# A change to a kernel

A Trainium2 kernel in raw Bass for eight cores. Each change is traced through the code before it is run; then its result is given, and at the end why.

## The reference

~~~python
import math
import jax, jax.numpy as jnp
from jax import lax
import numpy as np
D_MODEL = 1024
BATCH = 8
SEQ = 2048
DEPTH = 1
ATTN_WIDTH = 512
HEAD_DIM = 64
N_DIFF_HEADS = ATTN_WIDTH // (2 * HEAD_DIM)
CONV_WIDTH = 512
CONV_KERNEL = 31
N_BUCKETS = 32
MAX_DISTANCE = 128
Q_BLOCK = 128
LN_EPS = 1e-5
DEEPNORM_ALPHA = (2.0 * DEPTH) ** 0.25
DEEPNORM_BETA = (8.0 * DEPTH) ** -0.25
D_IN = 4 * ATTN_WIDTH + 3 * CONV_WIDTH + 2 * D_MODEL
SPLITS = (ATTN_WIDTH, 2 * ATTN_WIDTH, 3 * ATTN_WIDTH, 4 * ATTN_WIDTH,
          4 * ATTN_WIDTH + 2 * CONV_WIDTH, 4 * ATTN_WIDTH + 3 * CONV_WIDTH)
kernel_name = "hybrid_diffattn_conformer_gated_deepnorm"
def layer_norm(x, g, b):
    xf = x.astype(jnp.float32)
    mu = xf.mean(-1, keepdims=True)
    var = jnp.square(xf - mu).mean(-1, keepdims=True)
    return ((xf - mu) * lax.rsqrt(var + LN_EPS) * g + b).astype(x.dtype)
def rms_norm(x, g):
    xf = x.astype(jnp.float32)
    return (xf * lax.rsqrt(jnp.mean(xf * xf, -1, keepdims=True) + LN_EPS) * g).astype(x.dtype)
def t5_causal_bucket(q_pos, k_pos):
    n = jnp.maximum(q_pos[:, None] - k_pos[None, :], 0)
    max_exact = N_BUCKETS // 2
    nf = jnp.maximum(n, 1).astype(jnp.float32)
    large = max_exact + (jnp.log(nf / max_exact) / math.log(MAX_DISTANCE / max_exact)
                         * (N_BUCKETS - max_exact)).astype(jnp.int32)
    large = jnp.minimum(large, N_BUCKETS - 1)
    return jnp.where(n < max_exact, n, large)
def diff_attention(q, k, v, lam, rel_bias):
    B, S = q.shape[0], q.shape[1]
    nblk = S // Q_BLOCK
    scale = HEAD_DIM ** -0.5
    qb = q.reshape(B, nblk, Q_BLOCK, N_DIFF_HEADS, 2, HEAD_DIM).transpose(1, 0, 2, 3, 4, 5)
    k_pos = jnp.arange(S)
    def block(args):
        i, q_i = args
        q_pos = i * Q_BLOCK + jnp.arange(Q_BLOCK)
        s = jnp.einsum('bqhcd,bkhcd->bhcqk', q_i, k).astype(jnp.float32) * scale
        bias = rel_bias.astype(jnp.float32)[t5_causal_bucket(q_pos, k_pos)]
        bias = bias.transpose(2, 0, 1)[None, :, None]
        mask = k_pos[None, :] <= q_pos[:, None]
        s = jnp.where(mask, s + bias, -1e30)
        p = jax.nn.softmax(s, axis=-1)
        p = p[:, :, 0] - lam * p[:, :, 1]
        return jnp.einsum('bhqk,bkhe->bqhe', p.astype(v.dtype), v)
    o = lax.map(block, (jnp.arange(nblk), qb))
    return o.transpose(1, 0, 2, 3, 4).reshape(B, S, N_DIFF_HEADS, 2 * HEAD_DIM)
def causal_depthwise_conv(u, w, b):
    y = lax.conv_general_dilated(u, w[:, None, :], window_strides=(1,),
                                 padding=[(CONV_KERNEL - 1, 0)],
                                 dimension_numbers=('NWC', 'WIO', 'NWC'),
                                 feature_group_count=u.shape[-1])
    return y + b
def setup_inputs(seed: int = 0) -> dict:
    key = jax.random.key(seed)
    ks = jax.random.split(key, 16)
    f32 = jnp.float32
    x = jax.random.normal(ks[0], (BATCH, SEQ, D_MODEL), f32)
    w_in = jax.random.normal(ks[1], (DEPTH, D_MODEL, D_IN), f32) * D_MODEL ** -0.5
    col_scale = jnp.ones((D_IN,), f32).at[2 * ATTN_WIDTH:3 * ATTN_WIDTH].set(DEEPNORM_BETA)
    w_in = w_in * col_scale
    lambda_qk = jax.random.normal(ks[2], (DEPTH, 4, HEAD_DIM), f32) * 0.1
    subln_w = 1.0 + 0.02 * jax.random.normal(ks[3], (DEPTH, 2 * HEAD_DIM), f32)
    w_attn_proj = jax.random.normal(ks[4], (DEPTH, ATTN_WIDTH, D_MODEL), f32) * ATTN_WIDTH ** -0.5 * DEEPNORM_BETA
    conv_w = jax.random.normal(ks[5], (DEPTH, CONV_KERNEL, CONV_WIDTH), f32) * CONV_KERNEL ** -0.5
    conv_b = 0.02 * jax.random.normal(ks[6], (DEPTH, CONV_WIDTH), f32)
    conv_ln_g = 1.0 + 0.02 * jax.random.normal(ks[7], (DEPTH, CONV_WIDTH), f32)
    conv_ln_b = 0.02 * jax.random.normal(ks[8], (DEPTH, CONV_WIDTH), f32)
    w_conv_proj = jax.random.normal(ks[9], (DEPTH, CONV_WIDTH, D_MODEL), f32) * CONV_WIDTH ** -0.5 * DEEPNORM_BETA
    b_conv_proj = 0.02 * jax.random.normal(ks[10], (DEPTH, D_MODEL), f32)
    w_out = jax.random.normal(ks[11], (DEPTH, D_MODEL, D_MODEL), f32) * D_MODEL ** -0.5 * DEEPNORM_BETA
    post_ln_g = 1.0 + 0.02 * jax.random.normal(ks[12], (DEPTH, D_MODEL), f32)
    post_ln_b = 0.02 * jax.random.normal(ks[13], (DEPTH, D_MODEL), f32)
    rel_bias = 0.5 * jax.random.normal(ks[14], (N_BUCKETS, N_DIFF_HEADS), f32)
    return {"x": x, "w_in": w_in, "lambda_qk": lambda_qk, "subln_w": subln_w,
            "w_attn_proj": w_attn_proj, "conv_w": conv_w, "conv_b": conv_b,
            "conv_ln_g": conv_ln_g, "conv_ln_b": conv_ln_b, "w_conv_proj": w_conv_proj,
            "b_conv_proj": b_conv_proj, "w_out": w_out, "post_ln_g": post_ln_g,
            "post_ln_b": post_ln_b, "rel_bias": rel_bias}
def reference(x, w_in, lambda_qk, subln_w, w_attn_proj, conv_w, conv_b, conv_ln_g, conv_ln_b,
              w_conv_proj, b_conv_proj, w_out, post_ln_g, post_ln_b, rel_bias):
    B, S, _ = x.shape
    h = x
    for l in range(DEPTH):
        lambda_init = 0.8 - 0.6 * math.exp(-0.3 * l)
        proj = h @ w_in[l]
        q, k, v, g_attn, glu, g_conv, gates = jnp.split(proj, SPLITS, axis=-1)
        lq = lambda_qk[l].astype(jnp.float32)
        lam = jnp.exp(jnp.sum(lq[0] * lq[1])) - jnp.exp(jnp.sum(lq[2] * lq[3])) + lambda_init
        q = q.reshape(B, S, N_DIFF_HEADS, 2, HEAD_DIM)
        k = k.reshape(B, S, N_DIFF_HEADS, 2, HEAD_DIM)
        v = v.reshape(B, S, N_DIFF_HEADS, 2 * HEAD_DIM)
        o = diff_attention(q, k, v, lam, rel_bias)
        o = rms_norm(o, subln_w[l]) * (1.0 - lambda_init)
        o = o.reshape(B, S, ATTN_WIDTH) * jax.nn.silu(g_attn)
        y_attn = o @ w_attn_proj[l]
        a, bgate = jnp.split(glu, 2, axis=-1)
        u = a * jax.nn.sigmoid(bgate)
        u = causal_depthwise_conv(u, conv_w[l], conv_b[l])
        u = layer_norm(u, conv_ln_g[l], conv_ln_b[l])
        u = jax.nn.silu(u) * jax.nn.silu(g_conv)
        y_conv = u @ w_conv_proj[l] + b_conv_proj[l]
        gate_attn, gate_conv = jnp.split(gates, 2, axis=-1)
        merged = jax.nn.sigmoid(gate_attn) * y_attn + jax.nn.sigmoid(gate_conv) * y_conv
        out = merged @ w_out[l]
        h = layer_norm(DEEPNORM_ALPHA * h + out, post_ln_g[l], post_ln_b[l])
    return h
~~~

## The kernel

This version passes the check below. Parts that the changes do not touch are left out, as marked.

~~~python
import math
from contextlib import ExitStack
import numpy as np
import concourse.bass as bass
import concourse.mybir as mybir
from concourse.ap import AP
from concourse.bass_utils import run_bass_kernel_spmd
F32 = mybir.dt.float32
BF16 = mybir.dt.bfloat16
AF = mybir.ActivationFunctionType
ALU = mybir.AluOpType
N_CORES = 8
# ... lines 13 to 16 left out
LN_EPS = 1e-5
# ... lines 18 to 21 left out
class _Op:
    __slots__ = ("eng", "fn", "deps", "dma", "signal", "sem_key", "sig_val", "prev_ring")
# ... lines 24 to 26 left out
        self.dma = dma
# ... lines 28 to 32 left out
class Sched:
# ... lines 34 to 42 left out
    def add(self, eng, fn, reads=(), writes=(), banks=(), dma=False, after=()):
# ... lines 44 to 127 left out
    def emit(self):
        nc = self.nc
        with ExitStack() as es:
# ... lines 131 to 153 left out
            def run(ename):
                def body(eng):
                    waited = {}
                    for op in self.q[ename]:
# ... lines 158 to 170 left out
                        if op.dma:
                            ins.then_inc(sems[op.sem_key], 16)
                        elif op.signal:
                            ins.then_inc(sems[op.sem_key], 1)
# ... lines 175 to 195 left out
    def alloc(self, name, shape, dtype):
        esz = 2 if dtype == BF16 else 4
        size = esz
        for s in shape[1:]:
            size *= s
        size = (size + 31) // 32 * 32
        assert self.p + size <= self.end, (name, self.p, size, self.end)
        self.n += 1
        t = self.nc.alloc_sbuf_tensor_at("%s_%d" % (name, self.n), list(shape), dtype, offset=self.p)
        self.p += size
        return t
    def alloc_at(self, name, shape, dtype, offset):
        self.n += 1
        return self.nc.alloc_sbuf_tensor_at("%s_%d" % (name, self.n), list(shape), dtype, offset=offset)
# ... lines 210 to 232 left out
def host_prep(inputs, T, D):
    KC = D // 128
# ... lines 235 to 265 left out
def build(T=SEQ, D=D_MODEL):
    KC = D // 128
    NTB = T // 128
    NTT = T // 512
# ... lines 270 to 272 left out
    dt_in = lambda name, shape: nc.dram_tensor(name, list(shape), F32, kind="ExternalInput").ap()
# ... lines 274 to 276 left out
    wv_d = dt_in("w_v", [128, KC, 512])
    wab_d = dt_in("w_ab", [4, 128, KC, 256])
    wgc_d = dt_in("w_gc", [128, KC, 512])
# ... lines 280 to 296 left out
    S = Sched(nc)
    A = Arena(nc, 16512, 229344)
    pdd = [nc.alloc_psum_tensor("pd%d" % i, [128, 1024], F32) for i in range(4)]
    ps = [pdd[k // 2][:, (k % 2) * 512:(k % 2) * 512 + 512] for k in range(8)]
    pd = [pdd[2], pdd[3]]
    psb = [p.bitcast(BF16) for p in ps]
    def B(i):
        return ("ps", i)
    xT = A.alloc("xT", [128, KC, T], BF16)
    oaT = A.alloc("oaT", [128, 4, T], BF16)
    upad = A.alloc("upad", [128, 4, T + 32], BF16)
    ucT = upad
    ident = A.alloc("ident", [128, 128], BF16)
# ... lines 310 to 317 left out
    convb = A.alloc("convb", [128, 4], F32)
    clng = A.alloc("clng", [128, 4], F32)
    clnb = A.alloc("clnb", [128, 4], F32)
    hg = A.alloc("hg", [128, 4], F32)
    hb = A.alloc("hb", [128, 4], F32)
    qg = A.alloc("qg", [128, 4], F32)
    qb = A.alloc("qb", [128, 4], F32)
    bcp = A.alloc("bcp", [128, KC], F32)
    wh_off = A.p
    wh = [A.alloc("wh", [128, KC, 384], BF16) for _ in range(2)]
    wv_off = A.p
    wv = A.alloc("wv", [128, KC, 512], BF16)
    wab_off = A.p
    wab = [A.alloc("wab", [128, KC, 256], BF16) for _ in range(2)]
    w4_off = A.p
    w4 = A.alloc("w4", [128, 16, NQ, 32], BF16)
    late_off = A.p
    UW = 540
    NU4 = 2
    u4 = [A.alloc("u4", [128, 4, UW], BF16) for _ in range(NU4)]
    qT = [A.alloc("qT", [128, T], BF16) for _ in range(2)]
# ... lines 339 to 345 stand in the diff
    var_sb = A.alloc("var_sb", [128, 512], F32)
    rstd_c = A.alloc("rstd_c", [128, 512], F32)
    NTH = 3
    th = [A.alloc("th", [128, 512], F32) for _ in range(NTH)]
    NPT = 4
    pT2 = [A.alloc("pT", [128, 2, 512], BF16) for _ in range(NPT)]
    BT8 = A.alloc("BT8", [128, 4, 2, 128], BF16)
# ... lines 353 to 362 left out
    NSGA = 4
    sga = [A.alloc("sga", [128, 512], F32) for _ in range(NSGA)]
    end_att = A.p
    A.p = ycf_off
# ... lines 367 to 374 left out
    A.p = end_att
    table_keys = ["lamt", "lamp0", "lamp1", "relb", "relb1", "ohs"] + [("lhsg", h) for h in range(4)] + \
                 [("btf", i) for i in range(2)] + [("grep", i) for i in range(2)] + [("gfar", i) for i in range(2)]
    def load_wh(h, k=None):
        s = h % 2
        if k is None:
            S.add("pool", lambda e: e.dma_start(out=wh[s][:, :, :], in_=wh_d[h]), writes=[("wh", s)] + [("whc", s, kk) for kk in range(4)], dma=True)
        else:
            S.add("pool", lambda e: e.dma_start(out=wh[s][:, 2 * k:2 * k + 2, :], in_=wh_d[h][:, 2 * k:2 * k + 2, :]),
                  writes=[("whc", s, k)], dma=True)
    def wh_keys(h):
        return [("wh", h % 2)] + [("whc", h % 2, k) for k in range(4)]
    def load_wab(m):
        S.add("pool", lambda e: e.dma_start(out=wab[m % 2][:, :, :], in_=wab_d[m]), writes=[("wab", m % 2)], dma=True)
    def load_xT(t, k=None):
        if k is None:
            S.add("pool", lambda e: e.dma_start(out=xT[:, :, t * 512:(t + 1) * 512], in_=xt_d[t]), writes=[("xT", t)], dma=True)
        else:
            S.add("pool", lambda e: e.dma_start(out=xT[:, 2 * k:2 * k + 2, t * 512:(t + 1) * 512], in_=xt_d[t][:, 2 * k:2 * k + 2, :]),
                  writes=[("xTc", k)], dma=True)
    def xT_keys(t):
        return [("xT", t)] + ([("xTc", k) for k in range(4)] if t == 0 else [])
    S.add("dve", lambda e: e.memset(identf[:, :], 1.0), writes=["identf"])
# ... lines 398 to 412 stand in the diff
             (convw, convw_d, "convw"), (convb, convb_d, "convb"), (clng, clng_d, "clng"), (clnb, clnb_d, "clnb"),
             (bcp, bcp_d, "bcp")]
    for tt, src, key in small:
        if len(tt.shape) == 3:
            S.add("sp", (lambda tt=tt, src=src: lambda e: e.dma_start(out=tt[:, :, :], in_=src[:, :, :]))(), writes=[key], dma=True)
        else:
            S.add("sp", (lambda tt=tt, src=src: lambda e: e.dma_start(out=tt[:, :], in_=src))(), writes=[key], dma=True)
    S.add("dve", lambda e: e.tensor_copy(ident[:, :], identf[:, :]), reads=["identf"], writes=["ident"])
# ... lines 421 to 444 left out
    S.add("act", lambda e: e.activation(out=lams[:, 2:4], in_=lams[:, 0:2], func=AF.Exp), reads=["lams0", "lams1"],
          writes=["lams2"])
    S.add("dve", lambda e: e.scalar_tensor_tensor(out=neglam[:, :], in0=lams[:, 3:4], scalar=-LAMBDA_INIT, in1=lams[:, 2:3],
                                                  op0=ALU.add, op1=ALU.subtract), reads=["lams2"], writes=["neglam"])
    def late_tables():
        S.add("dve", lambda e: e.tensor_scalar(out=convw[:, :, :], in0=convw[:, :, :], scalar1=0.5, scalar2=None, op0=ALU.mult),
              reads=["convw"], writes=["convw"])
        S.add("dve", lambda e: e.tensor_tensor(out=w4[:, :, :, :].rearrange("p g q c -> p (g q) c"),
                                               in0=eye32[:, :].unsqueeze(1).to_broadcast([128, 16 * NQ, 32]),
                                               in1=convw[:, :, :].rearrange("p g q -> p (g q)").unsqueeze(2).to_broadcast([128, 16 * NQ, 32]),
                                               op=ALU.mult),
              reads=[("eye32", q) for q in range(4)] + ["convw"], writes=["w4"])
# ... lines 457 to 462 stand in the diff
        return "act" if evac_rr[0] % 2 == 0 else "dve"
    def copy_on(eng, out, in_):
        if eng == "act":
            return lambda e: e.copy(out=out, in_=in_)
        return lambda e: e.tensor_copy(out, in_)
    def mm_fm(w, c0, t, bank, keys):
        def mm(e):
            ins = None
            for c in range(KC):
                ins = e.matmul(ps[bank][:, :], w[:, c, c0:c0 + 128], xT[:, c, t * 512:(t + 1) * 512],
                               start=(c == 0), stop=(c == KC - 1))
            return ins
        S.add("pe", mm, reads=keys + xT_keys(t), banks=[B(bank)])
    def sink_qk(buf, key, h, t, bank, eng):
        S.add(eng, copy_on(eng, buf[h % 2][:, t * 512:(t + 1) * 512], ps[bank][:, :]), writes=[(key, h % 2, t)], banks=[B(bank)])
    def qk_unit(which, h, t, bank, eng):
        mm_fm(wh[h % 2], 0 if which == "qT" else 128, t, bank, wh_keys(h))
        sink_qk(qT if which == "qT" else kT, which, h, t, bank, eng)
    pcount = [0]
    def rot_bank():
        pcount[0] += 1
        return 4 + (pcount[0] - 1) % 4
    def v_unit(n):
        bank = rot_bank()
        def mm(e):
            ins = None
# ... lines 489 to 495 stand in the diff
    bt8_pending = []
    def flush_bt8():
        while bt8_pending:
            bt8_pending.pop(0)()
    def g_step(h):
        gb = 2 + h % 2
        flush_bt8()
        S.add("pe", lambda e: e.matmul(ps[gb][:, 0:384], lhsg[h][:, :], ohs[:, :], start=True, stop=True),
              reads=[("lhsg", h), "ohs"], banks=[B(gb)])
        S.add("dve", lambda e: e.tensor_copy(grep[h % 2][:, 383:384], ps[gb][:, 382:383]), writes=[("gfar", h % 2)], banks=[B(gb)])
        S.add("dve", lambda e: e.tensor_scalar(out=grep[h % 2][:, 0:383], in0=ps[gb][:, 0:383], scalar1=grep[h % 2][:, 383:384], scalar2=None,
                                               op0=ALU.subtract), reads=[("gfar", h % 2)], writes=[("grep", h % 2)], banks=[B(gb)])
        S.add("sp", lambda e: e.dma_start(out=gscr.ap()[h * 128:(h + 1) * 128, :], in_=grep[h % 2][:, :]),
              reads=[("grep", h % 2), ("gfar", h % 2)], writes=[("gscr", h)], dma=True)
        for dist in range(2):
            src = AP(gscr, h * 128 * 384 + dist * 128 + 127, [[383, 128], [1, 128]])
            S.add("sp", (lambda src=src, dist=dist: lambda e: e.dma_start(out=btf[dist][:, :], in_=src))(), reads=[("gscr", h)],
                  writes=[("btf", dist)], dma=True)
            bt8_pending.append((lambda dist=dist: lambda: S.add(
                "dve", lambda e: e.tensor_scalar(out=BT8[:, h, dist, :], in0=btf[dist][:, :], scalar1=8.0, scalar2=None, op0=ALU.mult),
                reads=[("btf", dist)], writes=[("BT8", h, dist)]))())
    for k in range(4):
# ... lines 518 to 541 stand in the diff
        return (thc[0] - 1) % NTH
    sgac = {}
    def ga_unit(h, t):
        s = len(sgac) % NSGA
        sgac[(h, t)] = s
# ... lines 547 to 567 stand in the diff
        sl = u4c[0] % NU4
        u4c[0] += 1
        u4slot[(t, cc)] = sl
        for gl in range(4):
            for sh in range(4):
                w = UW if sh < 3 else UW - 1
                S.add("sp", lambda e, gl=gl, sh=sh, w=w: e.dma_start(
                    out=u4[sl][32 * sh:32 * sh + 32, gl, 0:w],
                    in_=upad[32 * gl:32 * gl + 32, cc, t * 512 + sh:t * 512 + sh + w]),
                    reads=["upad0"] + [("u", cc, tt) for tt in range(max(0, t - 1), t + 1)],
                    writes=[("u4", sl, gl, sh)], dma=True)
    conv_order = [(t, cc) for t in range(NTT) for cc in range(4)]
    def conv_unit(t, cc):
        sl = u4slot[(t, cc)]
        def cv(e):
            ins = None
            for q in range(NQ):
                for gl in range(4):
                    ins = e.matmul(ps[FB][32 * gl:32 * gl + 32, :], w4[:, 4 * cc + gl, q, :],
# ... lines 587 to 597 stand in the diff
    def mean_unit(t):
        def stats(e):
            ins = None
            for cc in range(4):
                ins = e.matmul(ps[FB][:, :], onesdiv[:, :], ybf[:, cc, :], start=(cc == 0), stop=(cc == 3))
# ... lines 603 to 647 stand in the diff
    wcp = A.alloc_at("wcp", [128, 4, D], BF16, w4_off)
# ... lines 649 to 662 stand in the diff
        out = []
        for t in range(NTT):
# ... lines 665 to 680 stand in the diff
        out = []
        na, nb = len(a), len(b)
        i = j = 0
        while i < na or j < nb:
            if j >= nb or (i < na and i * nb <= j * na):
                out.append(a[i])
                i += 1
            else:
                out.append(b[j])
                j += 1
        return out
    def chain(*fs):
# ... lines 693 to 719 stand in the diff
        return ACCB[a // 3], (a % 3) * 130, (a % 3 == 0)
    def emit_scores(i):
        h, t, j = steps[i]
        r = j - 4 * t if j >= 4 * t else 0
        c0 = r * 128
        ncol = 512 - c0
        sb = [4 + (i % 2) * 2, 5 + (i % 2) * 2]
        hs = h % 2
        def sc(e):
            ins = None
            for c in range(2):
                pr = slice(c * 64, (c + 1) * 64)
                ins = e.matmul(ps[sb[c]][:, 0:ncol], kT[hs][pr, j * 128:(j + 1) * 128],
                               qT[hs][pr, t * 512 + c0:(t + 1) * 512], start=True, stop=True)
            for c in range(2):
                for dist in range(2):
                    qb_ = j + dist
                    if qb_ < 4 * t or qb_ >= 4 * t + 4:
                        continue
                    off = (qb_ - 4 * t) * 128 - c0
# ... lines 740 to 746 stand in the diff
        pdv = pd[i % 2][:, :].rearrange("p (c n) -> p c n", c=2)
        S.add("act", lambda e: e.activation(out=pT2[pi][:, :, 0:ncol], in_=pdv[:, :, 0:ncol], func=AF.Exp, scale=SCALE),
              writes=[("pT", pi)], banks=[B(sb[0]), B(sb[1])])
        info[i] = (r, c0, pi)
    def emit_pv(i):
        h, t, j = steps[i]
        r, c0, pi = info.pop(i)
        def pv(e):
            ins = None
            for c in range(2):
                for rr in range(r, 4):
                    bank, col, first = acc_loc(c, rr)
                    ins = e.matmul(ps[bank][:, col:col + 130], pT2[pi][:, c, rr * 128 - c0:(rr + 1) * 128 - c0],
                                   vaug[:, j, h, :], start=(j == 0 and first), stop=(j == 4 * t + rr), skip_group_check=True)
# ... lines 761 to 764 left out
    def tile_epilogue(h, t):
# ... lines 766 to 769 left out
        for bi, bank in enumerate(ACCB):
# ... lines 771 to 801 left out
        chunks.append(c_rstd)
        chunks.extend([None, None])
        for rr in range(4):
            def c_fin(rr=rr):
                S.add("dve", lambda e: e.scalar_tensor_tensor(out=oab[tb][:, rr, :], in0=od[ob][:, rr, :], scalar=rstd[ob][:, rr:rr + 1],
                                                              in1=subw8[:, :], op0=ALU.mult, op1=ALU.mult),
                      reads=[("rstd", ob), ("od", ob, rr), "subw8"], writes=[("oab", tb, rr)])
            chunks.append(c_fin)
        def c_tr():
            def tro(e):
                ins = None
                for rr in range(4):
                    ins = e.transpose(psb[FB][:, rr * 128:(rr + 1) * 128], oab[tb][:, rr, :], ident[:, :])
                return ins
            S.add("pe", tro, reads=[("oab", tb, rr) for rr in range(4)] + ["ident"], banks=[B(FB)])
            s = sgac[(h, t)]
            S.add("dve", lambda e: e.tensor_tensor(out=oaT[:, h, t * 512:(t + 1) * 512], in0=psb[FB][:, 0:512], in1=sga[s][:, :], op=ALU.mult),
                  reads=[("sga", s)], writes=[("oaT", h, t)], banks=[B(FB)])
        deferred_tr.append((cur_step[0] + 7, c_tr))
        pending.append(chunks)
    def drain(k):
        while k > 0 and pending:
            ch = pending[0]
            f = ch.pop(0)
            if f is not None:
                f()
            k -= 1
            if not ch:
                pending.pop(0)
    def cost(i):
# ... lines 832 to 837 stand in the diff
        if i < len(steps):
            h = steps[i][0]
            if i % per_head == 0:
                for g in range(h):
                    while groups[g]:
                        groups[g].pop(0)()
                total = sum(cost(n) for n in range(i, i + per_head))
                n_units = len(groups[h])
# ... lines 846 to 868 stand in the diff
        S.emit()
        return nc
    wg.extend([A.alloc("wg", [128, KC, 256], BF16) for _ in range(5, KC)])
    wout = A.alloc("wout", [128, KC, D], BF16)
    lng_bc = A.alloc("lng", [128, D], F32)
# ... lines 874 to 888 left out
    for tt, src, key in ((lng_bc, plg_d.partition_broadcast(128), "lng"), (lnb_bc, plb_d.partition_broadcast(128), "lnb")):
# ... lines 890 to 905 left out
    def merge_unit(m, t):
# ... lines 907 to 909 left out
        def mmC(e):
            ins = None
            for c in range(KC):
                ins = e.matmul(ps[bk[0]][:, :], wg[m][:, c, 0:128], xT[:, c, tok], start=(c == 0), stop=(c == KC - 1))
            for c in range(KC):
                ins = e.matmul(ps[bk[1]][:, :], wg[m][:, c, 128:256], xT[:, c, tok], start=(c == 0), stop=(c == KC - 1))
            for c in range(4):
                ins = e.matmul(ps[bk[2]][:, :], wap[:, c, m * 128:(m + 1) * 128], oaT[:, c, tok], start=(c == 0), stop=(c == 3))
            for c in range(4):
                ins = e.matmul(ps[bk[3]][:, :], wcp[:, c, m * 128:(m + 1) * 128], ucT[:, c, tok], start=(c == 0), stop=(c == 3))
            return ins
        S.add("pe", mmC, reads=[("wg", m), "wap", "wcp"] + [("oaT", c, t) for c in range(4)] + [("ucT", c, t) for c in range(4)],
              banks=[B(b) for b in bk])
# ... lines 923 to 933 left out
    def block_stages(n, b0):
# ... lines 935 to 960 left out
        def norm():
            S.add("act", lambda e: e.activation(out=hres[sl][:, :], in_=hres[sl][:, :], func=AF.Identity, scale=nmr[sl][:, 0:1],
                                                bias=nmr[sl][:, 1:2]),
# ... lines 964 to 971 left out
    def out_unit(t, pair):
        bk, _ = next_banks()
        mt = mergedT[t % 2]
        for i in range(2):
# ... lines 976 to 978 left out
            for hf in range(2):
                def mo(e, hf=hf, r=r, b0=b0):
                    ins = None
# ... lines 982 to 1005 left out
    key = (T, D)
    if key not in _CACHE:
# ... lines 1008 to 1012 left out
~~~

## The check

Each version is built for the chip and then run in the instruction-level simulator with its race detector on. The run must end, and the outputs must be finite and agree with the reference within bounds. A version can fail by a data race, a semaphore race, a deadlock, NaN or inf, wrong values, a read of memory that it has not written, or a refusal by the build. The simulator fills memory that was never written with NaN and refuses most reads of bytes that still belong to an earlier tile. The race detector takes semaphore waits and drains, with what follows from them, as order. Queue order serves between TensorE's matmuls and transposes, except in the row-tile case below; on another engine it does not order a compute instruction's write after an earlier compute instruction's read, whatever the distance. It also counts as data races, when nothing orders them, two engines on one PSUM bank and 32-partition quadrant, reads included; two matmuls from different row tiles of one tiling mode into one bank and quadrant; and two Pool instructions in which different Q7 cores both read or both write the same 16 partitions, the cores being counted from each operand's start partition. A wait on an engine's compute instruction covers its earlier compute instructions. Most reads of SBUF or PSUM bytes last written under another tensor's name are refused, padding included.

## Change 1, to the kernel above

~~~diff
--- before.py
+++ after.py
@@ -339,7 +339,8 @@
     kT = [A.alloc("kT", [128, T], BF16) for _ in range(2)]
     vaug = A.alloc("vaug", [128, NTB, 4, 130], BF16)
     ycf_off = A.p
-    ycf = A.alloc("ycf", [128, 4, 512], F32)
+    ycf = [A.alloc("ycf", [128, 4, 512], F32), A.alloc_at("ycf", [128, 4, 512], F32, wab_off)]
+    ab_keys = [("wab", i) for i in range(2)]
     ybf = A.alloc("ybf", [128, 4, 512], BF16)
     ysq = A.alloc("ysq", [128, 4, 512], BF16)
     mean_sb = A.alloc("mean_sb", [128, 512], F32)
@@ -398,15 +399,18 @@
     S.add("pool", lambda e: e.affine_select(out=identf[:, :], in_=identf[:, :], compare_op=ALU.is_equal, fill=0.0,
                                             base=0, pattern=[[-1, 128]], channel_multiplier=1),
           reads=["identf"], writes=["identf"])
+    def load_wv(k):
+        S.add("pool", lambda e: e.dma_start(out=wv[:, 2 * k:2 * k + 2, :], in_=wv_d[:, 2 * k:2 * k + 2, :]), writes=[("wvc", k)], dma=True)
     for k in range(4):
         load_xT(0, k)
-        load_wh(0, k)
-    S.add("pool", lambda e: e.dma_start(out=wv[:, :, :], in_=wv_d[:, :, :]), writes=["wv"], dma=True)
-    for t in range(1, NTT):
-        load_xT(t)
-    load_wh(1)
+        load_wv(k)
+    load_wh(0)
+    load_xT(1)
+    load_xT(2)
     load_wab(0)
+    load_xT(3)
     load_wab(1)
+    wv_keys = [("wvc", k) for k in range(4)]
     S.add("sp", lambda e: e.dma_start(out=relb[0:32, :], in_=relb_d[:, :]), writes=["relb"], dma=True)
     S.add("sp", lambda e: e.dma_start(out=ohs[:, :], in_=oh_d[:, :]), writes=["ohs"], dma=True)
     small = [(subw8, subln_d.partition_broadcast(128), "subw8"), (lamt, lam_d.partition_broadcast(128), "lamt"),
@@ -457,6 +461,8 @@
         for dst, src, key, fac in ((hg, clng, "clng", 0.5), (hb, clnb, "clnb", 0.5), (qg, clng, "clng", 0.25), (qb, clnb, "clnb", 0.25)):
             S.add("dve", lambda e, dst=dst, src=src, fac=fac: e.tensor_scalar(out=dst[:, :], in0=src[:, :], scalar1=fac, scalar2=None,
                                                                               op0=ALU.mult), reads=[key], writes=["clnf"])
+    def do(f, *a):
+        return lambda: f(*a)
     evac_rr = [0]
     def evac_engine():
         evac_rr[0] += 1
@@ -489,7 +495,9 @@
             for c in range(KC):
                 ins = e.matmul(ps[bank][:, :], xT[:, c, n * 128:(n + 1) * 128], wv[:, c, :], start=(c == 0), stop=(c == KC - 1))
             return ins
-        S.add("pe", mm, reads=["wv"] + xT_keys(n // 4), banks=[B(bank)])
+        S.add("pe", mm, reads=wv_keys + xT_keys(n // 4), banks=[B(bank)])
+        sink_v(n, bank)
+    def sink_v(n, bank):
         eng = evac_engine()
         S.add(eng, copy_on(eng, vaug[:, n, :, 0:128], ps[bank][:, :].rearrange("p (h e) -> p h e", h=4)),
               writes=[("v", n)], banks=[B(bank)])
@@ -518,24 +526,32 @@
         def mm0(e, k=k):
             ins = None
             for c in (2 * k, 2 * k + 1):
-                for mi in range(2):
-                    ins = e.matmul(ps[4 + mi][:, :], wh[0][:, c, mi * 128:(mi + 1) * 128], xT[:, c, 0:512],
+                for n in range(4):
+                    ins = e.matmul(ps[4 + n][:, :], xT[:, c, n * 128:(n + 1) * 128], wv[:, c, :],
                                    start=(c == 0), stop=(c == KC - 1))
             return ins
-        S.add("pe", mm0, reads=[("whc", 0, k), ("xTc", k)], banks=[B(4), B(5)])
-    sink_qk(qT, "qT", 0, 0, 4, "dve")
-    sink_qk(kT, "kT", 0, 0, 5, "act")
-    pcount[0] = 2
-    for t in range(NTT):
-        if t > 0:
-            qk_unit("qT", 0, t, rot_bank(), "dve")
-            qk_unit("kT", 0, t, rot_bank(), "act")
+        S.add("pe", mm0, reads=[("wvc", k), ("xTc", k)], banks=[B(4 + n) for n in range(4)])
+    for n in range(4):
+        sink_v(n, 4 + n)
+    qk_unit("qT", 0, 0, rot_bank(), "dve")
+    qk_unit("kT", 0, 0, rot_bank(), "act")
+    g_step(0)
+    for t in range(1, NTT):
+        qk_unit("qT", 0, t, rot_bank(), "dve")
+        qk_unit("kT", 0, t, rot_bank(), "act")
         for n in range(4 * t, 4 * t + 4):
             v_unit(n)
         g_step(t)
-    flush_bt8()
-    late_tables()
     FB = 3
+    cur_step = [0]
+    late = []
+    def later(k, f):
+        late.append((cur_step[0] + k, f))
+    def run_late(upto):
+        for due, f in list(late):
+            if due <= upto:
+                late.remove((due, f))
+                f()
     thc = [0]
     def next_th():
         thc[0] += 1
@@ -547,21 +563,23 @@
         i = next_th()
         mm_fm(wh[h % 2], 256, t, FB, wh_keys(h))
         S.add("act", lambda e: e.activation(out=th[i][:, :], in_=ps[FB][:, :], func=AF.Tanh, scale=0.5), writes=[("th", i)], banks=[B(FB)])
-        S.add("dve", lambda e: e.scalar_tensor_tensor(out=sga[s][:, :], in0=th[i][:, :], scalar=1.0, in1=ps[FB][:, :],
-                                                      op0=ALU.add, op1=ALU.mult),
-              reads=[("th", i)], writes=[("sga", s)], banks=[B(FB)])
+        later(1, lambda: S.add("dve", lambda e: e.scalar_tensor_tensor(out=sga[s][:, :], in0=th[i][:, :], scalar=1.0, in1=ps[FB][:, :],
+                                                                       op0=ALU.add, op1=ALU.mult),
+                               reads=[("th", i)], writes=[("sga", s)], banks=[B(FB)]))
     bth = {}
     def b_unit(m, t):
         i = next_th()
         bth[(m, t)] = i
-        mm_fm(wab[m % 2], 0, t, FB, [("wab", m % 2)])
-        S.add("act", lambda e: e.activation(out=th[i][:, :], in_=ps[FB][:, :], func=AF.Tanh, scale=0.5), writes=[("th", i)], banks=[B(FB)])
+        bank = rot_bank()
+        mm_fm(wab[m % 2], 0, t, bank, [("wab", m % 2)])
+        S.add("act", lambda e: e.activation(out=th[i][:, :], in_=ps[bank][:, :], func=AF.Tanh, scale=0.5), writes=[("th", i)], banks=[B(bank)])
     def a_unit(m, t):
         i = bth[(m, t)]
-        mm_fm(wab[m % 2], 128, t, FB, [("wab", m % 2)])
+        bank = rot_bank()
+        mm_fm(wab[m % 2], 128, t, bank, [("wab", m % 2)])
         S.add("dve", lambda e: e.scalar_tensor_tensor(out=upad[:, m, 30 + t * 512:30 + (t + 1) * 512], in0=th[i][:, :], scalar=1.0,
-                                                      in1=ps[FB][:, :], op0=ALU.add, op1=ALU.mult),
-              reads=[("th", i)], writes=[("u", m, t)], banks=[B(FB)])
+                                                      in1=ps[bank][:, :], op0=ALU.add, op1=ALU.mult),
+              reads=[("th", i)], writes=[("u", m, t)], banks=[B(bank)])
     u4c = [0]
     u4slot = {}
     def load_u4(t, cc):
@@ -587,11 +605,17 @@
                                    u4[sl][:, gl, 4 * q:4 * q + 512], start=(q == 0), stop=(q == NQ - 1))
             return ins
         S.add("pe", cv, reads=["w4", ("u4z", sl)] + [("u4", sl, gl, sh) for gl in range(4) for sh in range(4)], banks=[B(FB)])
-        S.add("dve", lambda e: e.tensor_scalar(out=ycf[:, cc, :], in0=ps[FB][:, :], scalar1=convb[:, cc:cc + 1], scalar2=None, op0=ALU.add),
-              reads=["convb"], writes=[("ycf", cc)], banks=[B(FB)], after=table_keys)
-        S.add("pool", lambda e: e.tensor_copy(ybf[:, cc, :], ycf[:, cc, :]), reads=[("ycf", cc)], writes=[("ybf", cc)], after=table_keys)
-        S.add("act", lambda e: e.activation(out=ysq[:, cc, :], in_=ycf[:, cc, :], func=AF.Square),
-              reads=[("ycf", cc)], writes=[("ysq", cc)], after=table_keys)
+        yb = ycf[t % 2]
+        yk = ("ycf", t % 2, cc)
+        def evict():
+            S.add("dve", lambda e: e.tensor_scalar(out=yb[:, cc, :], in0=ps[FB][:, :], scalar1=convb[:, cc:cc + 1], scalar2=None, op0=ALU.add),
+                  reads=["convb"], writes=[yk], banks=[B(FB)], after=table_keys + ab_keys if t < 2 else [])
+        def casts():
+            S.add("pool", lambda e: e.tensor_copy(ybf[:, cc, :], yb[:, cc, :]), reads=[yk], writes=[("ybf", cc)], after=table_keys if t == 0 else [])
+            S.add("act", lambda e: e.activation(out=ysq[:, cc, :], in_=yb[:, cc, :], func=AF.Square),
+                  reads=[yk], writes=[("ysq", cc)], after=table_keys if t == 0 else [])
+        later(1, evict)
+        later(2, casts)
         nxt = conv_order.index((t, cc)) + NU4
         if nxt < len(conv_order):
             load_u4(*conv_order[nxt])
@@ -603,45 +627,66 @@
             return ins
         S.add("pe", stats, reads=[("ybf", cc) for cc in range(4)] + ["onesdiv"], banks=[B(FB)])
         S.add("act", lambda e: e.copy(out=mean_sb[:, :], in_=ps[FB][:, :]), writes=["mean_sb"], banks=[B(FB)])
-        S.add("dve", lambda e: e.tensor_tensor(out=var_sb[:, :], in0=mean_sb[:, :], in1=mean_sb[:, :], op=ALU.mult),
-              reads=["mean_sb"], writes=["var_sb"])
+        later(1, lambda: S.add("dve", lambda e: e.tensor_tensor(out=var_sb[:, :], in0=mean_sb[:, :], in1=mean_sb[:, :], op=ALU.mult),
+                               reads=["mean_sb"], writes=["var_sb"]))
     def var_unit(t):
+        yb = ycf[t % 2]
         def stats(e):
             ins = None
             for cc in range(4):
                 ins = e.matmul(ps[FB][:, :], onesdiv[:, :], ysq[:, cc, :], start=(cc == 0), stop=(cc == 3))
             return ins
         S.add("pe", stats, reads=[("ysq", cc) for cc in range(4)] + ["onesdiv"], banks=[B(FB)])
-        S.add("dve", lambda e: e.scalar_tensor_tensor(out=var_sb[:, :], in0=ps[FB][:, :], scalar=LN_EPS, in1=var_sb[:, :],
-                                                      op0=ALU.add, op1=ALU.subtract),
-              reads=["var_sb"], writes=["var_sb"], banks=[B(FB)])
-        S.add("act", lambda e: e.activation(out=var_sb[:, :], in_=var_sb[:, :], func=AF.Ln), reads=["var_sb"], writes=["var_sb"])
-        S.add("act", lambda e: e.activation(out=rstd_c[:, :], in_=var_sb[:, :], func=AF.Exp, scale=-0.5),
-              reads=["var_sb"], writes=["rstd_c"])
+        def variance():
+            S.add("dve", lambda e: e.scalar_tensor_tensor(out=var_sb[:, :], in0=ps[FB][:, :], scalar=LN_EPS, in1=var_sb[:, :],
+                                                          op0=ALU.add, op1=ALU.subtract),
+                  reads=["var_sb"], writes=["var_sb"], banks=[B(FB)])
+        def root():
+            S.add("act", lambda e: e.activation(out=var_sb[:, :], in_=var_sb[:, :], func=AF.Ln), reads=["var_sb"], writes=["var_sb"])
+            S.add("act", lambda e: e.activation(out=rstd_c[:, :], in_=var_sb[:, :], func=AF.Exp, scale=-0.5),
+                  reads=["var_sb"], writes=["rstd_c"])
+        def centre(cc):
+            S.add("dve", lambda e: e.tensor_tensor(out=yb[:, cc, :], in0=yb[:, cc, :], in1=mean_sb[:, :], op=ALU.subtract),
+                  reads=["mean_sb"], writes=[("ycf", t % 2, cc)])
+        def scale(cc):
+            S.add("pool", lambda e: e.tensor_tensor(out=yb[:, cc, :], in0=yb[:, cc, :], in1=rstd_c[:, :], op=ALU.mult),
+                  reads=["rstd_c"], writes=[("ycf", t % 2, cc)])
+        def act(cc):
+            j = next_th()
+            S.add("act", lambda e: e.activation(out=th[j][:, :], in_=yb[:, cc, :], func=AF.Tanh, scale=hg[:, cc:cc + 1], bias=hb[:, cc:cc + 1]),
+                  reads=[("ycf", t % 2, cc), "clnf"], writes=[("th", j)])
+            later(1, lambda: affine(cc))
+            later(2, lambda: silu(cc, j))
+        def affine(cc):
+            S.add("dve", lambda e: e.tensor_scalar(out=yb[:, cc, :], in0=yb[:, cc, :], scalar1=qg[:, cc:cc + 1], scalar2=qb[:, cc:cc + 1],
+                                                   op0=ALU.mult, op1=ALU.add), reads=["clnf"], writes=[("ycf", t % 2, cc)])
+        def silu(cc, j):
+            S.add("dve", lambda e: e.scalar_tensor_tensor(out=ucT[:, cc, t * 512:(t + 1) * 512], in0=th[j][:, :], scalar=1.0, in1=yb[:, cc, :],
+                                                          op0=ALU.add, op1=ALU.mult),
+                  reads=[("th", j), ("ycf", t % 2, cc)], writes=[("ucT", cc, t)],
+                  after=[("u", cc, tt) for tt in range(max(0, t - 1), t + 1)])
+        later(1, variance)
+        later(2, root)
         for cc in range(4):
-            S.add("dve", lambda e, cc=cc: e.tensor_tensor(out=ycf[:, cc, :], in0=ycf[:, cc, :], in1=mean_sb[:, :], op=ALU.subtract),
-                  reads=["mean_sb"], writes=[("ycf", cc)])
-    def gc_unit(t, cc):
+            later(1 + cc, do(centre, cc))
+            later(4 + cc, do(scale, cc))
+            later(5 + cc, do(act, cc))
+    def gc_unit(t, cc, rot=False):
         i = next_th()
         u = ucT[:, cc, t * 512:(t + 1) * 512]
-        mm_fm(wv, cc * 128, t, FB, ["wgc"])
-        S.add("act", lambda e: e.activation(out=th[i][:, :], in_=ps[FB][:, :], func=AF.Tanh, scale=0.5), writes=[("th", i)], banks=[B(FB)])
-        S.add("dve", lambda e: e.scalar_tensor_tensor(out=th[i][:, :], in0=th[i][:, :], scalar=1.0, in1=ps[FB][:, :],
-                                                      op0=ALU.add, op1=ALU.mult),
-              reads=[("th", i)], writes=[("th", i)], banks=[B(FB)])
-        S.add("pool", lambda e: e.tensor_tensor(out=ycf[:, cc, :], in0=ycf[:, cc, :], in1=rstd_c[:, :], op=ALU.mult),
-              reads=["rstd_c"], writes=[("ycf", cc)])
-        j = next_th()
-        S.add("act", lambda e: e.activation(out=th[j][:, :], in_=ycf[:, cc, :], func=AF.Tanh, scale=hg[:, cc:cc + 1], bias=hb[:, cc:cc + 1]),
-              reads=[("ycf", cc), "clnf"], writes=[("th", j)])
-        S.add("dve", lambda e: e.tensor_scalar(out=ycf[:, cc, :], in0=ycf[:, cc, :], scalar1=qg[:, cc:cc + 1], scalar2=qb[:, cc:cc + 1],
-                                               op0=ALU.mult, op1=ALU.add), reads=["clnf"], writes=[("ycf", cc)])
-        S.add("dve", lambda e: e.scalar_tensor_tensor(out=ycf[:, cc, :], in0=th[j][:, :], scalar=1.0, in1=ycf[:, cc, :],
-                                                      op0=ALU.add, op1=ALU.mult),
-              reads=[("th", j)], writes=[("ycf", cc)])
-        S.add("dve", lambda e: e.tensor_tensor(out=u, in0=ycf[:, cc, :], in1=th[i][:, :], op=ALU.mult),
-              reads=[("ycf", cc), ("th", i)], writes=[("ucT", cc, t)],
-              after=[("u", cc, tt) for tt in range(max(0, t - 1), t + 1)])
+        bank = rot_bank() if rot else FB
+        mm_fm(wv, cc * 128, t, bank, ["wgc"])
+        S.add("act", lambda e: e.activation(out=th[i][:, :], in_=ps[bank][:, :], func=AF.Tanh, scale=0.5), writes=[("th", i)], banks=[B(bank)])
+        def fin():
+            S.add("dve", lambda e: e.scalar_tensor_tensor(out=th[i][:, :], in0=th[i][:, :], scalar=1.0, in1=ps[bank][:, :],
+                                                          op0=ALU.add, op1=ALU.mult),
+                  reads=[("th", i)], writes=[("th", i)], banks=[B(bank)])
+            S.add("dve", lambda e: e.tensor_tensor(out=u, in0=u, in1=th[i][:, :], op=ALU.mult),
+                  reads=[("th", i)], writes=[("ucT", cc, t)])
+        if rot:
+            fin()
+        else:
+            later(1, fin)
     wg_off = [wh_off + k * KC * 512 for k in range(3)] + [wv_off, wv_off + KC * 512]
     wg = [A.alloc_at("wg", [128, KC, 256], BF16, off) for off in wg_off]
     wap = A.alloc_at("wap", [128, 4, D], BF16, wab_off)
@@ -649,14 +694,12 @@
     def load_wg(m, after=()):
         S.add("pool", lambda e: e.dma_start(out=wg[m][:, :, :], in_=wg_d[m]), writes=[("wg", m)], dma=True, after=after)
     def load_wgc():
-        S.add("pool", lambda e: e.dma_start(out=wv[:, :, :], in_=wgc_d[:, :, :]), writes=["wgc"], dma=True, after=["wv"])
+        S.add("pool", lambda e: e.dma_start(out=wv[:, :, :], in_=wgc_d[:, :, :]), writes=["wgc"], dma=True, after=wv_keys)
     def load_wap():
         S.add("pool", lambda e: e.dma_start(out=wap[:, :, :], in_=wap_d), writes=["wap"], dma=True,
-              after=[("wab", 0), ("wab", 1)])
+              after=[("ycf", 1, cc) for cc in range(4)])
     def load_wcp():
         S.add("pool", lambda e: e.dma_start(out=wcp[:, :, :], in_=wcp_d), writes=["wcp"], dma=True, after=["w4"])
-    def do(f, *a):
-        return lambda: f(*a)
     torder = (3, 0, 2, 1)
     LOOK = 2
     def qk_units(h):
@@ -665,16 +708,10 @@
             out.append(do(qk_unit, "kT", h, t, FB, "dve"))
             out.append(do(qk_unit, "qT", h, t, FB, "act"))
         return out
-    def ba_units(m):
-        out = []
-        for t in range(NTT):
-            out.append(do(b_unit, m, t))
-            out.append(do(a_unit, m, t))
-        return out
     def conv_units(t):
         return [do(conv_unit, t, cc) for cc in range(4)] + [do(mean_unit, t), do(var_unit, t)]
-    def gc_units(t):
-        return [do(gc_unit, t, cc) for cc in range(4)]
+    def gc_units(t, rot=False):
+        return [do(gc_unit, t, cc, rot) for cc in range(4)]
     def ga_units(h):
         return [do(ga_unit, h, t) for t in torder]
     def spread(a, b):
@@ -693,27 +730,38 @@
         return lambda: [f() for f in fs]
     def tail_of(units, f):
         return units[:-1] + [chain(units[-1], f)]
-    rest = []
+    for m in range(4):
+        for t in range(NTT):
+            b_unit(m, t)
+            a_unit(m, t)
+            if m == 0 and t == 1:
+                flush_bt8()
+            if m == 1 and t == 0:
+                load_wab(2)
+            if m == 2 and t == 0:
+                load_wab(3)
+                load_wgc()
+                load_wh(1)
+        if m == 0:
+            late_tables()
+        if m < NU4:
+            load_u4(0, m)
+    wh_all = [("wh", 0), ("wh", 1)]
     groups = [
-        spread(ga_units(0), tail_of(ba_units(0), do(load_wab, 2)) + tail_of(ba_units(1), do(load_wab, 3))) + qk_units(1),
-        spread(tail_of(ga_units(1), do(load_wh, 3)), ba_units(2) + tail_of(ba_units(3), chain(do(load_u4, 0, 0), do(load_u4, 0, 1), load_wap)))
-        + qk_units(2),
-        spread(ga_units(2), qk_units(3)) + conv_units(0) + gc_units(0) + conv_units(1),
-        spread(tail_of(ga_units(3), chain(*[do(load_wg, m, [("wh", 0), ("wh", 1)] + [("whc", s, k) for s in range(2) for k in range(4)])
-                                            for m in range(3)])),
-               gc_units(1) + conv_units(2) + gc_units(2) + tail_of(conv_units(3), load_wcp)),
+        spread(conv_units(0), spread(ga_units(0), qk_units(1))),
+        spread(conv_units(1), spread(ga_units(1), qk_units(2))),
+        spread(conv_units(2), spread(ga_units(2), qk_units(3))),
+        spread(conv_units(3), spread(tail_of(ga_units(3), chain(*[do(load_wg, m, wh_all) for m in range(3)])), gc_units(0) + gc_units(1))),
     ]
-    groups[0][0] = chain(groups[0][0], load_wgc)
-    groups[0][4] = chain(groups[0][4])
-    groups[1][0] = chain(do(load_wh, 2), groups[1][0])
-    rest = tail_of(gc_units(3), chain(do(load_wg, 3, ["wgc"]), do(load_wg, 4, ["wgc"])))
+    groups[1][1] = chain(do(load_wh, 2), groups[1][1])
+    groups[2][1] = chain(do(load_wh, 3), groups[2][1])
+    rest = gc_units(2, True) + gc_units(3, True)
     steps = [(h, t, j) for h in range(4) for t in torder for j in range(4 * t + 4)]
     ptc = [0]
     tcount = [0]
     info = {}
     pending = []
     deferred_tr = []
-    cur_step = [0]
     ACCB = [0, 1, 2]
     def acc_loc(c, rr):
         a = c * 4 + rr
@@ -740,7 +788,8 @@
                     ins = e.matmul(ps[sb[c]][:, off:off + 128], ident[:, :], BT8[:, h, dist, :], start=False, stop=True,
                                    skip_group_check=True)
             return ins
-        S.add("pe", sc, reads=[("kT", hs, j // 4), ("qT", hs, t), ("BT8", h, 0), ("BT8", h, 1), "ident"],
+        near = [("BT8", h, dist) for dist in range(2) if 4 * t <= j + dist < 4 * t + 4]
+        S.add("pe", sc, reads=[("kT", hs, j // 4), ("qT", hs, t), "ident"] + near,
               banks=[B(sb[0]), B(sb[1])])
         pi = ptc[0] % NPT
         ptc[0] += 1
@@ -832,6 +881,7 @@
         h, t, j = steps[i]
         return 0.35 + 0.65 * min(4, 4 * t + 4 - j) / 4
     done = 0.0
+    last_unit = [-2]
     per_head = len(steps) // 4
     for i in range(len(steps) + LOOK):
         cur_step[0] = i
@@ -846,23 +896,35 @@
                 done = 0.0
             done += cost(i)
             emit_scores(i)
-        if deferred_tr and deferred_tr[0][0] <= i:
+        first = LOOK <= i < len(steps) + LOOK and steps[i - LOOK][2] == 0
+        due = i < len(steps) and groups[h] and (n_units - len(groups[h]) + 0.5) * total < done * n_units
+        gap = i - last_unit[0]
+        if deferred_tr and deferred_tr[0][0] <= i and gap >= 2:
             deferred_tr.pop(0)[1]()
-        elif i < len(steps) and groups[h] and (n_units - len(groups[h])) * total < done * (n_units + 0.999):
+            last_unit[0] = i - 1
+        elif due and gap >= 2 or i < len(steps) and first and groups[h] and gap >= 2:
             groups[h].pop(0)()
+            last_unit[0] = i
         if i >= LOOK:
             emit_pv(i - LOOK)
             drain(4)
-    for g in range(4):
-        while groups[g]:
-            groups[g].pop(0)()
+        run_late(i)
+    cur_step[0] += 1
+    assert not any(groups[:3])
+    for f in groups[3]:
+        f()
     drain(10 ** 6)
+    run_late(10 ** 6)
     for f in rest[:2]:
         f()
     while deferred_tr:
         deferred_tr.pop(0)[1]()
     for f in rest[2:]:
         f()
+    load_wap()
+    load_wcp()
+    load_wg(3, ["wgc"])
+    load_wg(4, ["wgc"])
     S.soft_barrier()
     A.p = late_off
     if _DBG.get("stop") == "B":
~~~

### Trace

1. Hunks in order.
 - `ycf` becomes two buffers, the second at `wab_off`; `ab_keys` is new.
 - Loads: `wv` in four chunks under `("wvc", k)`; `wh(0)` whole; `wh(1)` later.
 - `do` moves up.
 - `v_unit` reads `wv_keys`, with `sink_v` split out.
 - The opening matmul makes V into banks 4-7; `g_step(0)` moves ahead of the loop over `t`.
 - `late`, `later` and `run_late` form a deferral list.
 - `ga_unit` defers its DVE read of bank 3; `b_unit`/`a_unit` use rotating banks.
 - `conv_unit`, `mean_unit`, `var_unit` defer their followers; normalisation and silu move into `var_unit`.
 - `gc_unit` now multiplies `ucT` in place.
 - `load_wgc`, `load_wap`: new `after` keys.
 - Groups are rebuilt; b/a units run before attention.
 - The bias reads in `emit_scores` shrink to `near`.
 - The step loop gains `gap`, `first`, `due`, `run_late(i)`; the end is reordered.

2. Aliased `ycf[1]`: 4·512·4 = 8192 bytes. `wab` is two buffers of 8·256·2 = 4096, so it fits exactly. The first write, `evict` for t=1, carries `after=table_keys + ab_keys`; all `wab` readers are added before attention. Each `yb[:, cc, :]` is written in full before `casts` reads it. `wap` goes over it only `after=[("ycf", 1, cc) ...]`, added at the end. This holds.

3. Opening V: for k=0, c is 0 and 1, each writing banks 4..7; `start` is at c=0 and `stop` at c=7, one group per bank. `sink_v(n, 4 + n)` uses the same banks, and `rot_bank` then begins at 4 with B(4) tracked. PE reads `("wvc", k)` and `("xTc", k)`, written by the loads. No fault.

4. `wab` slots: `load_wab(2)` follows m=1, t=0, when every m=0 read has been added; `load_wab(3)` follows m=2, t=0, when m=1 is finished. `load_wgc` comes after all V matmuls, with `after=wv_keys`. All of `BT8` is flushed by m=0, t=1, before any scores; `near` names exactly the distances the matmul loop uses.

5. `ucT = upad`: does silu at t destroy what a later load needs? It writes columns 512t..512t+511; `load_u4(t+1)` starts at 512(t+1). The same tile's load was added earlier and is a reader of `("u", cc, t)`, which silu names in `after`. Closed.

6. Deferral list. Does every deferred function run? `run_late` loops over `list(late)`, a copy. `act` itself calls `later(1, ... affine)` and `later(2, ... silu)`, which append to `late` and not to the copy. Inside the step loop the next `run_late(i)` picks them up. At the end there is one call, `run_late(10 ** 6)`; anything that an `act` appends during it is never run. So the question is when `var_unit(3)` is issued.

7. Steps: 40 per head (16+4+12+8), 160 in all, with the loop over i = 0..161. Group 3 is `spread` of 6 conv units with 12 others: a0, b0, b1, a1, b2, b3, and so on. The a-items are at 0, 3, 6, 9, 12, 15, so `var_unit(3)` is index 15 of 18. Cost total: 40 - 4·0.975 = 36.1. Unit k is due when done > (k+0.5)·36.1/18.

8. For k=15 the threshold is 31.086. Head-3 tiles are t=3, 0, 2, 1; after three tiles done = 32 - 2.925 = 29.075. Local steps 32, 33, 34 give 30.075, 31.075, 32.075, so it is due no earlier than local 34, i = 154. Could `first` pop it sooner? `first` falls at locals 2, 18, 22 and 34, and each pop moves the count by one against a pace of about two steps per unit.
 Running it: k0..k3 pop at 1, 3, 5, 7. A transpose due at 8 takes 9, then k4..k8 pop at 10, 12, 14, 16, 18. k9 and k10 pop at 21 and 23. Transposes at 25 and 28 (taking the epilogue to be added when the tile's last PV is; its call is left out) leave k11 at 26 and k12 at 29. Then k13 is at 31, k14 at 33, and k15 at 35, i = 155. Without those transposes k15 would still not come before 154.

9. `var_unit(3)` at 155: `later(5 + cc, do(act, cc))` gives due 160, 161, 162, 163. The loop's last `run_late` is at 161. Acts 0 and 1 run there, and their affine and silu are in `late` or already run. Acts 2 and 3 run in `run_late(10 ** 6)`; their `affine` and `silu` are appended during that pass and dropped. Even with the issue at 154, act 3 (due 162) loses them. No later line calls `run_late`: the printed tail goes on to `rest`, the loads and `soft_barrier`.

10. Effect: for t=3, cc=2 and 3, `ucT[:, cc, 1536:2048]` is never overwritten with the normalised conv output. It holds the raw padded `u` from `a_unit`. `gc_unit(3, cc)` then runs `tensor_tensor(out=u, in0=u, in1=th[i])` on it, and `merge_unit` reads it under `("ucT", c, t)`. The bytes are finite, written, and under the same tensor name, so nothing is refused.

11. Is that access also unordered? `fin` on DVE overwrites bytes which the `load_u4(3, cc)` DMA read. The conv matmul waits for that DMA, `evict` on DVE waits for PE, and `fin` comes later on DVE; order follows through semaphores. No race arises here.

12. A second look at `th`, NTH=3: in the final pass the copy holds act 2, act 3, then silu 0, affine 1, silu 1. Act 3 takes act 0's slot before silu 0 is added, so silu 0 for t=3 reads act 3's tanh. Key order makes that synchronised but wrong.

13. Other PSUM uses: deferred reads of bank 3 come one step after the unit, with `gap >= 2` before the next, and B(FB) tracks the engines. Pool's `scale` touches only SBUF. A hang has no source here: each wait is on an op added earlier.

14. Weighing: the lost silu and the slot clash are fixed by Python issue order, so they hold on every schedule. They leave two of four channel groups (and a third mis-scaled) wrong over the last 512 tokens, with errors of the order of the conv branch itself. No race, refusal or unwritten read was found ahead of them. The forecast is finite outputs that disagree with the reference.

Verdict before the run: it gives wrong values (chance of passing: 4 in 100).

### Result

The version gave wrong values.

~~~text
output 0 (8, 2048, 1024): relative error 7.603e-02 (under 2e-2 is asked for); farthest at (2, 1629, 913): 0.37097835540771484 for -0.8438658714294434
~~~

## Trying a fix

Steps 6, 9 and 12 found it: row 1629 of the message lies in t=3 (1536 to 2047), whose last silus vanish or read another act's `th`. The slot clash also threatens the loop: units take slots between `act` and `silu`. Paced draining and a one-step lifetime close both.

~~~diff
--- before.py
+++ after.py
@@ -657,5 +657,5 @@
                   reads=[("ycf", t % 2, cc), "clnf"], writes=[("th", j)])
             later(1, lambda: affine(cc))
-            later(2, lambda: silu(cc, j))
+            later(1, lambda: silu(cc, j))
         def affine(cc):
             S.add("dve", lambda e: e.tensor_scalar(out=yb[:, cc, :], in0=yb[:, cc, :], scalar1=qg[:, cc:cc + 1], scalar2=qb[:, cc:cc + 1],
@@ -910,10 +910,15 @@
             drain(4)
         run_late(i)
-    cur_step[0] += 1
+    def settle():
+        while late:
+            cur_step[0] += 1
+            run_late(cur_step[0])
     assert not any(groups[:3])
+    settle()
     for f in groups[3]:
         f()
+        settle()
     drain(10 ** 6)
-    run_late(10 ** 6)
+    settle()
     for f in rest[:2]:
         f()
~~~

`settle` advances one step at a time until `late` is empty, so functions added by `act` run before `gc_unit`. With `silu` one step after `act`, at most one unit and one further `act` take slots between them, so three slots suffice; `affine` is still added first. No space is added. The remaining risk is a fault in left-out lines or a race that the wrong values did not reveal. Chance of passing: 88 in 100.

The patched version passed the check.

The run confirms outputs within bounds with both hunks; neither was tested alone, and the version was not run on a chip. The patch cures the fault and keeps the deferral, giving up one step between `act` and `silu`. By count one `th`-taking unit does fall between `act` and `silu` in the loop: the first `ga_unit` of heads 1 to 3 pops at local 4, after act 3 of the previous head's `var_unit` (local 3) and before its silu (local 5). It takes the slot that silu 1 read at local 3, so no clash arose there, and `later(1, ...)` for `silu` is margin against another pacing. The code shows no other place to mend.

## Why change 1 failed

A list that defers work must be drained until it is empty when its entries append others, and, where they share rotating slots, in an order that reads each slot before its reuse, such as due order here; the one pass over a copy did neither. That rule comes from the Python of the kernel, not from the hardware. The starting kernel was protected because `gc_unit` issued these operations at once, in program order. A chip would get the same instruction list, hence the same wrong values (not run).

The trace in hindsight. Steps 6 to 10 decided it, with the right cause. Step 8 is false in its early pops: "k0..k3 pop at 1, 3, 5, 7" leaves out head 2's transpose due at local 0. Recounted, that transpose runs at 1 and k0..k3 pop at 2, 4, 6, 9. "A transpose due at 8 takes 9" is also false, since it takes 8; k4..k8 then pop at 11, 13, 15, 17, 19. From k9 at 21 the counts agree, so k15 at 35 and i = 155 stand. Step 12's list of the final pass leaves out scale 3, which sits between act 2 and act 3. Step 8 rested on a left-out epilogue call and said so. Step 12's slot clash was real; in the patched version `silu` one step after `act` puts silu 0 in the loop's `run_late(i)` at i = 161, before act 3 takes the slot. The run reports no race or hang, as steps 11 and 13 expected.

To carry over. When a change defers instructions through a list whose entries append further entries, run the last drain by hand: check that it reaches entries added while it runs and takes them in an order, such as due order, in which rotating slots are read before reuse.
